# A change to a kernel

A Trainium2 kernel in Tile. Each change is traced through the code before it is run; then its result is given, and at the end why.

## The inputs

From the reference program:

~~~python
D_MODEL = 1024
BATCH = 1
SEQ = 1024
DEPTH = 1
CHUNK = 64
N_META = 16
EPS = 1e-6
NEG = -1e30
ML_HEADS = 4
ML_DQK = 128
ML_DV = 256
ML_CONV = 4
GATE_CAP = 15.0
RT_HEADS = 4
RT_DQK = 128
RT_DV = 256
ROPE_BASE = 10000.0
D_MIX = ML_HEADS * ML_DV + RT_HEADS * RT_DV
COLUMN_SIZES = (
    ML_HEADS * ML_DQK,
    ML_HEADS * ML_DQK,
    ML_HEADS * ML_DV,
    ML_HEADS * ML_DV,
    ML_HEADS,
    ML_HEADS,
    RT_HEADS * RT_DQK,
    RT_HEADS * RT_DQK,
    RT_HEADS * RT_DV,
    RT_HEADS * RT_DV,
)
D_IN = sum(COLUMN_SIZES)
D_FF = 2816
FFN_CONV = 3
kernel_name = "hymba_mlstm_retention_convffn"
_drawn_inputs = setup_inputs
def setup_inputs(seed: int = 0) -> dict:
    key = jax.random.key(seed)
    ks = jax.random.split(key, 20)
    f32 = jnp.float32
    nrm = lambda k, s, sc: jax.random.normal(k, s, f32) * sc
    return {
        "x": nrm(ks[0], (BATCH, SEQ, D_MODEL), 1.0),
        "meta_tokens": nrm(ks[1], (N_META, D_MODEL), 1.0),
        "norm_mix_g": 1.0 + nrm(ks[2], (DEPTH, D_MODEL), 0.02),
        "w_in": nrm(ks[3], (DEPTH, D_MODEL, D_IN), D_MODEL ** -0.5),
        "ml_conv_w": nrm(ks[4], (DEPTH, ML_CONV, 2 * ML_HEADS * ML_DQK), ML_CONV ** -0.5),
        "ml_b_i": nrm(ks[5], (DEPTH, ML_HEADS), 0.1),
        "ml_b_f": jnp.linspace(3.0, 6.0, ML_HEADS, dtype=f32)[None, :] + nrm(ks[6], (DEPTH, ML_HEADS), 0.1),
        "ml_norm_g": 1.0 + nrm(ks[7], (DEPTH, ML_HEADS * ML_DV), 0.02),
        "rt_norm_g": 1.0 + nrm(ks[8], (DEPTH, RT_HEADS * RT_DV), 0.02),
        "w_out": nrm(ks[9], (DEPTH, D_MIX, D_MODEL), D_MIX ** -0.5),
        "norm_ffn_g": 1.0 + nrm(ks[10], (DEPTH, D_MODEL), 0.02),
        "w_up": nrm(ks[11], (DEPTH, D_MODEL, D_FF), D_MODEL ** -0.5),
        "w_gate": nrm(ks[12], (DEPTH, D_MODEL, D_FF), D_MODEL ** -0.5),
        "ffn_conv_w": nrm(ks[13], (DEPTH, FFN_CONV, D_FF), FFN_CONV ** -0.5),
        "w_down": nrm(ks[14], (DEPTH, D_FF, D_MODEL), D_FF ** -0.5),
        "norm_final_g": 1.0 + nrm(ks[15], (D_MODEL,), 0.02),
    }
def setup_inputs(seed=0):
    import zlib
    import numpy as np
    out = dict(_drawn_inputs(seed))
    spreads = {}
    factors = {'ml_b_i': 64.0,
     'ml_norm_g': 81.505,
     'rt_norm_g': 77.357,
     'norm_ffn_g': 12.533,
     'norm_final_g': 23.495}
    for name, (base, spread) in spreads.items():
        noise = np.random.default_rng([zlib.crc32(name.encode()), seed]).standard_normal(out[name].shape)
        drawn = base * np.exp(spread * noise) if base else spread * noise
        out[name] = __import__('jax').numpy.asarray(drawn.astype(out[name].dtype))
    for name, factor in factors.items():
        out[name] = (out[name] * factor).astype(out[name].dtype)
    return out
~~~

## The kernel

This version passes the check below. Parts that the changes do not touch are left out, as marked.

~~~python
import math
from contextlib import ExitStack
import numpy as np
import concourse.bass as bass
import concourse.tile as tile
from concourse import mybir
from concourse._compat import with_exitstack
F32 = mybir.dt.float32
F32R = mybir.dt.float32r
AF = mybir.ActivationFunctionType
ALU = mybir.AluOpType
PS = bass.MemoryType.PSUM
DR = bass.MemoryType.DRAM
P = 128
D = 1024
KB = D // P
META = 16
SEQ = 1024
T = META + SEQ
KEEP = 14
H = 4
DV = 256
FF = 2816
NFB = FF // P
NPAIR = NFB // 2
HB = 4 * P
XW = SEQ // 2 + 2
EPS = 1e-6
NEG = -1e30
KSCALE = 128.0 ** -0.5
UN = 4 * 264
CH = [(0, META)] + [(META + i * P, P) for i in range(SEQ // P)]
NCH = len(CH)
R36 = NCH * H
PIECES = [(0, 400, (0, 1, 2, 3)), (400, 784, (4, 5, 6)), (784, 1040, (7, 8))]
WMAX = 400
def piece_of(c):
    for i, (_, _, cs) in enumerate(PIECES):
        if c in cs:
            return i
def log_gamma():
    return np.log1p(-np.exp2(-(5.0 + np.arange(H, dtype=np.float64))))
V_MIX, V_FFN, V_FIN, V_MLG, V_RTG, V_CONV, V_FCONV, V_BI, V_BF = 0, 8, 16, 24, 32, 40, 72, 138, 139
V_N = 140
C_ID, C_M01, C_GV, C_GV0, C_EPS = 0, 128, 256, 260, 264
C_N = 268
@with_exitstack
def body(ctx, tc, h_in, vecs, cst, mask_in, rot, w_v0, w_v, w_fm, w_out, w_up, w_gate, w_down, out):
    nc = tc.nc
    lg = log_gamma()
    per = ctx.enter_context(tc.tile_pool(name="per", bufs=1))
    wraw = ctx.enter_context(tc.tile_pool(name="wraw", bufs=2))
    wsp = ctx.enter_context(tc.tile_pool(name="wsp", bufs=3))
    tmp = ctx.enter_context(tc.tile_pool(name="tmp", bufs=2))
    spare = {}
    def spare_tile(kind, name):
        if isinstance(spare[kind], list):
            spare[kind].append(spare[kind].pop(0))
            return spare[kind][-1]
        pool, tag, bufs, n = spare[kind]
        return pool.tile([P, n], F32, tag=tag, name=name, bufs=bufs)
    ps = ctx.enter_context(tc.tile_pool(name="ps", bufs=1, space=PS))
    dram = ctx.enter_context(tc.tile_pool(name="dram", bufs=1, space=DR))
    vec = per.tile([P, V_N], F32, name="vec")
    cs = per.tile([P, C_N], F32, name="cs")
    resid = per.tile([P, KB, T], F32, name="resid")
    uhf = per.tile([P, KB * T], F32R, name="uhf")
    ulf = per.tile([P, KB * T], F32R, name="ulf")
    uh, ul = (x.rearrange("p (k t) -> p k t", k=KB) for x in (uhf, ulf))
    mixed = ExitStack()
    mxp = mixed.enter_context(tc.tile_pool(name="mxp", bufs=1, side="right"))
    mh = mxp.tile([P, 2, T - KEEP], F32R, name="mh")
    ml = mxp.tile([P, 2, T - KEEP], F32R, name="ml")
    epsc = per.tile([P, 1], F32, name="epsc")
    Rb = per.tile([P, T], F32, name="Rb")
    ident = cs[:, C_ID:C_ID + P]
    NP = [(0, 144), (144, 400), (400, 784), (784, 1040)]
    nc.sync.dma_start(resid[:, :, 0:144], h_in[:, :, 0:144])
    nc.sync.dma_start(vec, vecs)
    nc.vector.memset(epsc, EPS)
    nc.scalar.activation(Rb[:, 0:1], epsc, AF.Square)
    PSB = {"pp": 3, "sA": 2, "num": 1, "upd": 1, "tr": 1}
    def pp(name, tag="pp"):
        return ps.tile([P, 512], F32, tag=tag, name=name, bufs=PSB[tag])
# ... lines 85 to 87 left out
    def unit(key, src, n, eng="pool"):
        units.append((key, src, n, eng))
    def raw_tile(nm):
        return wraw.tile([P, UN], F32, tag="raw", name="raw_" + nm)
    def split_tiles(nm):
        return [wsp.tile([P, UN], F32R, tag=t, name=f"{t}_{nm}") for t in ("hi", "lo")]
    def issue(upto):
        while issued[0] < min(upto, len(units)):
            u = units[issued[0]]
            issued[0] += 1
# ... lines 98 to 107 left out
            if key[:2] == ("w", 7):
                o = 3 * 4 * XW + key[2] * D
                hi, lo = uhf[:, o:o + D], ulf[:, o:o + D]
            else:
                hi, lo = split_tiles(nm)
            for i, (c0, c1) in enumerate(zip(cuts, cuts[1:])):
                e = nc.vector if eng == "dve" and i % 2 == 0 else nc.gpsimd
                nc.scalar.copy(hi[:, c0:c1], raw[:, c0:c1])
                e.tensor_tensor(lo[:, c0:c1], raw[:, c0:c1], hi[:, c0:c1].bitcast(F32), ALU.subtract)
            ready[key] = (hi, lo, raw)
    order = {}
    def need(key, ahead):
        if not order:
            order.update({u[0]: i for i, u in enumerate(units)})
        issue(order[key] + 1 + ahead)
        return ready[key]
    def u_v(h):
        for half in range(2):
            if h == 0:
                unit(("v", 0, half), w_v0[half], 4 * 264, eng="dve")
            else:
                unit(("v", h, half), w_v[h - 1, half], 4 * 256, eng="dve" if half else "pool")
    def u_f(h, kind, eng="pool"):
        j = {"q": 0, "k": 1, "o": 2}[kind]
        for b in range(2 if kind == "o" else 1):
            unit((kind, h, b), w_fm[h, j + b], D, eng=eng)
    def u_wo(h):
        for j in range(2):
            unit(("w", h, j), w_out[h, j], D)
# ... lines 137 to 149 left out
    fraws = {}
    fseq = [(kind, i) for i in range(NPAIR) for kind in ("up", "ga", "dn")]
    fsrc = {"up": w_up, "ga": w_gate, "dn": w_down}
    def fetch(u):
        if u >= len(fseq) or u in fraws or len(fpool) < 2 and u:
            return
        kind, i = fseq[u]
        r = []
        for j in range(2):
            nm = f"{kind}{i}_{j}"
            t = raw_tile(nm) if u % 2 == 0 else fpool[1].tile([P, 2 * HB], F32, tag="fraw", name="fraw_" + nm, bufs=2)
            nc.sync.dma_start(t[:, :2 * HB], fsrc[kind][i, j])
            r.append((t[:, :HB], t[:, HB:2 * HB], t[:, :2 * HB]))
        fraws[u] = r
    def fsplit(nm, srcs):
        hi, lo = split_tiles(nm)
        o = 0
        for x in srcs:
            n = x.shape[1]
            nc.scalar.copy(hi[:, o:o + n], x)
            nc.gpsimd.tensor_tensor(lo[:, o:o + n], x, hi[:, o:o + n].bitcast(F32), ALU.subtract)
            o += n
        return hi, lo
    def fsums(u):
        if (u, "s1") in fraws:
            return
        (a11, a12, _), (a21, a22, _) = fraws[u]
        s1 = fraws[u, "s1"] = fpool[0].tile([P, HB], F32, tag="s1", name=f"s1_{u}", bufs=1)
        nc.vector.tensor_tensor(s1, a21, a22, ALU.add)
        nc.vector.tensor_tensor(a21, a21, a11, ALU.subtract)
        nc.vector.tensor_tensor(a11, s1, a11, ALU.subtract)
    def fstep(u, s):
        kind, i = fseq[u]
        nm = f"{kind}{i}_{s}"
        fetch(u)
        (a11, a12, r0), (a21, a22, r1) = fraws[u]
        if s:
            fetch(u + 1)
        if kind == "dn":
            return fsplit(nm, [(r0, r1)[s]])
        if s == 0:
            return fsplit(nm, [r0])
        if s == 1:
            fsums(u)
            return fsplit(nm, [a11, a21])
        if s == 2:
            return fsplit(nm, [a22, fraws[u, "s1"]])
        nc.vector.tensor_tensor(a12, a12, a11, ALU.subtract)
        return fsplit(nm, [a12])
    fu = [(u, s) for u, (kind, _) in enumerate(fseq) for s in range(2 if kind == "dn" else 4)]
    for u, s in fu:
        units.append((fseq[u] + (s,), lambda u=u, s=s: fstep(u, s)))
    def gained(kb, t0, t1, gcol, dve=False):
        g = vec[:, gcol + kb:gcol + kb + 1]
        if dve:
            nc.vector.tensor_scalar(uh[:, kb, t0:t1], resid[:, kb, t0:t1], g, None, ALU.mult)
        else:
            nc.scalar.activation(uh[:, kb, t0:t1], resid[:, kb, t0:t1], AF.Copy, scale=g)
        nc.vector.scalar_tensor_tensor(ul[:, kb, t0:t1], resid[:, kb, t0:t1], g, uh[:, kb, t0:t1].bitcast(F32), ALU.mult, ALU.subtract)
    def squares(ss, kb, t0, t1, nm, eng=None):
        n = t1 - t0
        dst = ss if kb == 0 else spare_tile("sq", f"sq{nm}_{kb}")
        nc.scalar.activation(dst[:, :n], resid[:, kb, t0:t1], AF.Square)
        if kb:
            (eng or nc.vector).tensor_tensor(ss[:, :n], ss[:, :n], dst[:, :n], ALU.add)
    def squares2(ss, t0, t1, nm):
        n = t1 - t0
        sq = [None] * KB
        for kb in (0, 4, 1, 5, 2, 6, 3, 7):
            sq[kb] = ss if kb == 0 else spare_tile("sq", f"sq{nm}_{kb}")
            nc.scalar.activation(sq[kb][:, :n], resid[:, kb, t0:t1], AF.Square)
            if kb % 4:
                e, b = (nc.vector, ss) if kb < 4 else (nc.gpsimd, sq[4])
                e.tensor_tensor(b[:, :n], b[:, :n], sq[kb][:, :n], ALU.add)
        nc.vector.tensor_tensor(ss[:, :n], ss[:, :n], sq[4][:, :n], ALU.add)
    def sumsq(nm):
        return spare_tile("ss", "ss" + nm)
    def rms(ss, t0, t1, nm, col, rb, ptags=("tr", "num")):
# ... lines 228 to 233 left out
        while o < n:
            subs.append((o, min(P, n - o)))
            o += P
        ns = len(subs)
        pc = ps.tile([P, 512], F32, tag=ptags[0], name="pc" + nm)
        for i, (o, w) in enumerate(subs):
            nc.tensor.matmul(pc[:w, i:i + 1], ss[:, o:o + w], cs[:, C_M01 + P - 1:C_M01 + P], start=True, stop=True)
        i0 = 1 if subs[0][1] < P else 0
        if i0:
            w = subs[0][1]
            nc.scalar.activation(col[:w, 0:1], pc[:w, 0:1], AF.Sqrt, bias=epsc[:w], scale=1.0 / D)
            nc.vector.reciprocal(col[:w, 0:1], col[:w, 0:1])
        nc.scalar.activation(col[:, i0:ns], pc[:, i0:ns], AF.Sqrt, bias=epsc, scale=1.0 / D)
        nc.vector.reciprocal(col[:, i0:ns], col[:, i0:ns])
        pr = ps.tile([P, 512], F32, tag=ptags[1], name="pr" + nm)
        for i, (o, w) in enumerate(subs):
            nc.tensor.matmul(pr[:, o:o + w], col[:w, i:i + 1].to_broadcast([w, P]), ident[:w, :w], start=True, stop=True)
        nc.scalar.copy(rb, pr[:, :n])
    mix = ExitStack()
    st = mix.enter_context(tc.tile_pool(name="st", bufs=1))
    wk = mix.enter_context(tc.tile_pool(name="wk", bufs=2))
    cols = st.tile([P, 3, R36], F32, name="cols")
    dec = st.tile([P, R36], F32, name="dec")
    sigs = [st.tile([P, 2, PIECES[1][1] - KEEP], F32, name="sig"), mxp.tile([P, 2, T - PIECES[2][0]], F32, name="sig2")]
    def sig(b, p):
        t0, t1, _ = PIECES[p]
        return sigs[1][:, b] if p == 2 else sigs[0][:, b, max(t0, KEEP) - KEEP:t1 - KEEP]
    gts = st.tile([P, 2, NCH, H], F32, name="gts")
    nc.gpsimd.memset(gts[:, :, 0, :], 0.0)
    scr = dram.tile([2, R36, P], F32, name="scr")
    Rc = st.tile([P, NCH], F32, name="Rc")
    Rg = st.tile([P, H, NCH], F32, name="Rg")
    ug = st.tile([P, KB, 32], F32, name="ug")
    mask = st.tile([P, P], F32, name="mask")
    A1 = st.tile([P, T], F32, name="A1")
    A2 = st.tile([P, T], F32, name="A2")
    qT = st.tile([P, T], F32, name="qT")
    kT = st.tile([P, T], F32, name="kT")
    vh = st.tile([P, NCH, DV + 2], F32R, name="vh")
    vl = st.tile([P, NCH, DV + 2], F32R, name="vl")
    nc.gpsimd.memset(vh[:, 0, :].bitcast(F32), 0.0)
    nc.gpsimd.memset(vl[:, 0, :].bitcast(F32), 0.0)
    nc.gpsimd.memset(vh[:, :, DV:].bitcast(F32), 0.0)
    nc.gpsimd.memset(vl[:, :, DV:].bitcast(F32), 0.0)
    nc.gpsimd.memset(vh[:, :, DV:DV + 1].bitcast(F32), 1.0)
    def v_evac(h, c, L, src):
        r = Rc[:L, c:c + 1] if h < H else Rg[:L, h - H, c:c + 1]
        nc.scalar.activation(vh[:L, c, :DV], src[:L, :DV], AF.Copy, scale=r)
        nc.vector.scalar_tensor_tensor(vl[:L, c, :DV], src[:L, :DV], r, vh[:L, c, :DV].bitcast(F32), ALU.mult, ALU.subtract)
        if h == 0:
            nc.vector.tensor_scalar(gts[:L, :, c, :], src[:L, DV:DV + 8].rearrange("p (a b) -> p a b", a=2), Rc[:L, c:c + 1], None, ALU.mult)
    def v_group(h, c, tag="pp"):
        t0, L = CH[c]
        nv = 264 if h == 0 else 256
        U = [need(("v", h, i), 2 - i) for i in range(2)]
        pv = pp(f"pv{h}_{c}", tag)
        if c == 0:
# ... lines 291 to 294 left out
            t = wk.tile([P, WMAX], F32, tag="cv", name=f"v0_{h}", bufs=2)[:META]
            nc.scalar.copy(t[:, :nv], pv[:META, :nv])
            for j in range(1, 4):
                nc.vector.tensor_tensor(t[:, :nv], pv[32 * j:32 * j + META, :nv], t[:, :nv], ALU.add)
            return lambda: v_evac(h, 0, META, t)
        for kb in range(KB):
            hi, lo, _ = U[kb // 4]
            o = (kb % 4) * nv
            a, b = uh[:, kb, t0:t0 + L], ul[:, kb, t0:t0 + L]
            nc.tensor.matmul(pv[:L, :nv], a, hi[:, o:o + nv], start=kb == 0, stop=False)
            nc.tensor.matmul(pv[:L, :nv], a, lo[:, o:o + nv], start=False, stop=False)
            nc.tensor.matmul(pv[:L, :nv], b, hi[:, o:o + nv], start=False, stop=kb == KB - 1)
        return lambda: v_evac(h, c, L, pv)
    def fm_mms(pt, U, t0, t1):
        hi, lo, _ = U
        n = t1 - t0
        for kb in range(KB):
            a, b = hi[:, kb * P:(kb + 1) * P], lo[:, kb * P:(kb + 1) * P]
            nc.tensor.matmul(pt[:, :n], a, uh[:, kb, t0:t1], start=kb == 0, stop=False)
            nc.tensor.matmul(pt[:, :n], a, ul[:, kb, t0:t1], start=False, stop=False)
            nc.tensor.matmul(pt[:, :n], b, uh[:, kb, t0:t1], start=False, stop=kb == KB - 1)
    halo = {}
    def qk_group(h, kind, p):
        t0, t1, _ = PIECES[p]
        n = t1 - t0
        U = need((kind, h, 0), 2)
        pt = pp(f"p{kind}{h}_{p}")
        fm_mms(pt, U, t0, t1)
        dst = (qT if kind == "q" else kT)[:, t0:t1]
        raw = wk.tile([P, WMAX + 4], F32, tag="rawp", name=f"r{kind}{h}_{p}", bufs=2)
        if h < H:
# ... lines 326 to 333 left out
            cv = wk.tile([P, WMAX], F32, tag="cv", name=f"cv{kind}{h}_{p}", bufs=2)
# ... lines 335 to 338 left out
        else:
            nc.vector.tensor_tensor(raw[:, :n], pt[:, :n], Rb[:, t0:t1], ALU.mult)
            sw = wk.tile([P, WMAX], F32, tag="cv", name=f"sw{kind}{h}_{p}", bufs=2)
# ... lines 342 to 345 left out
    def o_group(h, b, p):
        t0, t1, _ = PIECES[p]
        t0 = max(t0, KEEP)
        n = t1 - t0
        U = need(("o", h, b), 2)
        pt = pp(f"po{h}_{b}_{p}")
        fm_mms(pt, U, t0, t1)
        s = sig(b, p)
        nc.vector.tensor_tensor(s, pt[:, :n], Rb[:, t0:t1], ALU.mult)
        nc.scalar.activation(s, s, AF.Sigmoid if h < H else AF.Silu)
    wtags = ("pp", "sA", "pp", "num", "pp", "sA", "upd")
    def wo_group(h, mb, p):
        t0, t1, _ = PIECES[p]
        t0 = max(t0, KEEP)
        n = t1 - t0
        s = slice(t0 - KEEP, t1 - KEEP)
        hi, lo, _ = need(("w", h, mb // 4), 1)
        pt = pp(f"pw{h}_{mb}_{p}", wtags[(p * 8 + mb) % 7] if h == 7 and p else "pp")
        for kt in range(2):
            o = (kt * 4 + mb % 4) * P
            a, b = hi[:, o:o + P], lo[:, o:o + P]
            nc.tensor.matmul(pt[:, :n], a, mh[:, kt, s], start=kt == 0, stop=False)
            nc.tensor.matmul(pt[:, :n], a, ml[:, kt, s], start=False, stop=False)
            nc.tensor.matmul(pt[:, :n], b, mh[:, kt, s], start=False, stop=kt == 1)
        nc.vector.tensor_tensor(resid[:, mb, t0:t1], pt[:, :n], resid[:, mb, t0:t1], ALU.add)
    def gates():
        nrow = [0]
        nsm = [0]
        def row(nm):
            i = nrow[0]
            nrow[0] += 1
            return (A1, A2)[i // 8][:R36, (i % 8) * P:(i % 8 + 1) * P]
        def small(p, n):
            i = nsm[0]
            nsm[0] += n
            return A2[:p, 6 * P + i:6 * P + i + n]
        pg = ps.tile([P, 512], F32, tag="sA", name="pg", bufs=2)
# ... lines 383 to 410 left out
        pe = ps.tile([P, 512], F32, tag="sA", name="pe", bufs=2)
        nc.tensor.transpose(pe[0:1, 0:R36], b[:, P - 1:P], ident[:R36, :R36])
        nc.tensor.transpose(pe[0:1, 64:64 + R36], ce, ident[:R36, :R36])
        be = small(1, R36)
# ... lines 415 to 428 left out
        pf = ps.tile([P, 512], F32, tag="sA", name="pf", bufs=2)
# ... lines 430 to 443 left out
        nc.scalar.activation(b, b, AF.Exp, scale=2.0)
        nc.vector.tensor_scalar(t, t, math.log(KSCALE), None, ALU.add)
        pt = ps.tile([P, 512], F32, tag="sA", name="pt", bufs=2)
# ... lines 447 to 471 left out
    def split(src, n, nm, tag, eng):
        nb = 1 if tag == "S" else 2
        hi = wk.tile([P, n], F32R, tag=tag + "h", name=f"{nm}h", bufs=nb)
        lo = wk.tile([P, n], F32R, tag=tag + "l", name=f"{nm}l", bufs=nb)
        nc.scalar.copy(hi, src)
        eng.tensor_tensor(lo, src, hi.bitcast(F32), ALU.subtract)
        return hi, lo
    def scan_a(h, c):
        t0, L = CH[c]
        q, k = qT[:, t0:t0 + L], kT[:, t0:t0 + P]
        s = ps.tile([P, 512], F32, tag="sA", name=f"s{h}_{c}", bufs=2)
        nc.tensor.matmul(s[:, :L], k, q, start=True, stop=True)
        ptf = wk.tile([P, P], F32, tag="pt", name=f"pt{h}_{c}", bufs=2)
        last = c == NCH - 1
        kw = qd = None
        if not last:
            nc.tensor.transpose(s[:, P:2 * P], k, ident)
            kh = wk.tile([P, P], F32R, tag="kwh", name=f"kwh{h}_{c}", bufs=2)
            kl = wk.tile([P, P], F32R, tag="kwl", name=f"kwl{h}_{c}", bufs=2)
            kw = (kh, kl)
        if h < H:
# ... lines 493 to 497 left out
            if c:
                qf = wk.tile([P, P], F32, tag="qd", name=f"qd{h}_{c}", bufs=1)
# ... lines 500 to 508 left out
        pt = split(ptf[:, :L], L, f"pt{h}_{c}", "pt", nc.gpsimd)
        pre[c] = (pt, kw, qd)
    def mm3(out, a, b, start, stop):
        nc.tensor.matmul(out, a[0], b[0], start=start, stop=False)
        nc.tensor.matmul(out, a[0], b[1], start=False, stop=False)
        nc.tensor.matmul(out, a[1], b[0], start=False, stop=stop)
    def scan_b(h, c):
        L = CH[c][1]
        p = piece_of(c)
        slot = PIECES[p][2].index(c)
        nv = DV + 2 if h < H else DV
        pt, kw, qd = pre.pop(c)
        v = (vh[:, c, :nv], vl[:, c, :nv])
        if slot == 0:
            num = mxp.tile([P, 4, DV + 2], F32, tag="num", name=f"num{h}_{p}", bufs=1)
            mv = mxp.tile([P, 4, 2], F32, tag="mv", name=f"mv{h}_{p}", bufs=2)
# ... lines 525 to 530 left out
        if c < NCH - 1:
            up = ps.tile([P, 512], F32, tag="upd", name=f"u{h}_{c}")
            mm3(up[:, :nv], kw, v, True, True)
        pn = ps.tile([P, 512], F32, tag="num", name=f"n{h}_{c}")
# ... lines 535 to 539 left out
        if c < NCH - 1:
            C = wk.tile([P, DV + 2], F32, tag="C", name=f"C{h}_{c}", bufs=2)
# ... lines 542 to 549 left out
        sb = wk.tile([P, 6], F32, tag="bn", name=f"bn{h}_{c}", bufs=2)
        nc.vector.bn_stats(sb[:L], num[:L, slot, :DV])
        nc.vector.bn_aggr(mv[:L, slot, :], sb[:L])
    def post_steps(h, p):
        t0, t1, chs = PIECES[p]
        n = len(chs)
        m = {}
        def stats():
            num, mv = outs.pop(p)
            z = mxp.tile([P, 4], F32, tag="z", name=f"z{h}_{p}", bufs=2)
# ... lines 560 to 566 left out
            else:
                nc.scalar.activation(z[:, :n], mv[:, 0:n, 1], AF.Sqrt, bias=cs[:, C_EPS + h - H:C_EPS + h - H + 1])
            nc.vector.reciprocal(z[:, :n], z[:, :n])
            for i, c in enumerate(chs):
                L = CH[c][1]
                nc.vector.tensor_scalar(num[:L, i, :DV], num[:L, i, :DV], mv[:L, i, 0:1], z[:L, i:i + 1], ALU.subtract, ALU.mult)
            m["num"] = num
        def half(b):
            num = m["num"]
            tr = ps.tile([P, 512], F32, tag="tr", name=f"tr{h}_{p}_{b}")
            for i, c in enumerate(chs):
                c0, L = CH[c]
                nc.tensor.transpose(tr[:, c0 - t0:c0 - t0 + L], num[:L, i, b * P:(b + 1) * P], ident[:L, :L])
            a0 = max(t0, KEEP)
            w = t1 - a0
            s = slice(a0 - KEEP, t1 - KEEP)
            mx = mxp.tile([P, WMAX], F32, tag="mx", name=f"mx{h}_{p}_{b}", bufs=2)
            g = (V_MLG if h < H else V_RTG) + (h % H) * 2 + b
            nc.vector.scalar_tensor_tensor(mx[:, :w], tr[:, a0 - t0:t1 - t0], vec[:, g:g + 1], sig(b, p), ALU.mult, ALU.mult)
            nc.scalar.copy(mh[:, b, s], mx[:, :w])
            nc.vector.tensor_tensor(ml[:, b, s], mx[:, :w], mh[:, b, s].bitcast(F32), ALU.subtract)
        return [stats, lambda: half(0), lambda: half(1)]
    def ab(h, c):
        def f():
            if c + 1 < NCH:
                scan_a(h, c + 1)
            scan_b(h, c)
        return f
    def merge(main, side, start=0, stop=None):
        stop = len(main) if stop is None else stop
        done = 0
        for i, m in enumerate(main):
            m()
            if i + 1 > start:
                want = len(side) * min(i + 1 - start, stop - start) // (stop - start)
                while done < want:
                    side[done]()
                    done += 1
        while done < len(side):
            side[done]()
            done += 1
    spare["sq"] = [t[:, o:o + WMAX] for t in (qT, kT, A1, A2) for o in (0, WMAX)]
    spare["ss"] = (mxp, "mx", 2, WMAX)
    issue(2)
    nc.sync.dma_start(cs, cst)
    nc.sync.dma_start(mask, mask_in)
    for t0, t1 in NP[1:]:
        nc.sync.dma_start(resid[:, :, t0:t1], h_in[:, :, t0:t1])
    tags = {1: "pp", 0: "pp", 2: "pp", 3: "sA", 4: "sA", 5: "num", 6: "upd", 7: "pp", 8: "pp"}
    chunks = [(1, 0), (2, 3), (4, 5, 6), (7, 8)]
    evacs = []
    def first_norm(i):
        t0, t1 = NP[i]
        ss = sumsq(f"a{t0}")
        squares2(ss, t0, t1, f"a{t0}")
        rms(ss, t0, t1, f"a{t0}", Rc[:, min(chunks[i]):max(chunks[i]) + 1], Rb[:, t0:t1], ptags=("tr", "tr"))
        for f in evacs[i]:
            f()
    for i, (t0, t1) in enumerate(NP):
        for kb in range(KB):
            gained(kb, t0, t1, V_MIX, dve=i == 0 or kb % 4 == 0)
        if i == 0:
            nc.vector.tensor_tensor(ug, resid[:, :, :32], vec[:, V_MIX:V_MIX + KB].rearrange("p (k o) -> p k o", o=1).to_broadcast([P, KB, 32]), ALU.mult)
        evacs.append([v_group(0, c, tags[c]) for c in chunks[i]])
        if i:
            first_norm(i - 1)
    first_norm(3)
    for h in range(H):
        nc.gpsimd.tensor_tensor(Rg[:META, h, 0:1], Rc[:META, 0:1], cs[:META, C_GV0 + h:C_GV0 + h + 1], ALU.mult)
        nc.gpsimd.tensor_scalar(Rg[:, h, 1:], Rc[:, 1:], cs[:, C_GV + h:C_GV + h + 1], None, ALU.mult)
    for kind in "qk":
        for p in range(3):
            qk_group(0, kind, p)
            if kind == "q" and p == 0:
                gates()
    tables(0)
    for h in range(8):
        A = lambda c, h=h: (lambda: scan_a(h, c))
        B = lambda c, h=h: ab(h, c)
        merge([lambda b=b, p=p: o_group(h, b, p) for b in range(2) for p in range(3)], [A(0), B(0), B(1), B(2), B(3)])
        side = [[], post_steps(h, 0) + [B(4), B(5)], [B(6)] + post_steps(h, 1) + [B(7)]]
        if h == 7:
            break
        if h:
            for p in range(3):
                merge([lambda mb=mb: wo_group(h - 1, mb, p) for mb in range(8)], side[p])
            side = []
        else:
            side = side[0] + side[1] + side[2]
        side += [B(8)] + post_steps(h, 2)
        merge([lambda c=c: v_group(h + 1, c)() for c in range(NCH)], side)
        tables(h + 1)
        for kind in "qk":
            for p in range(3):
                qk_group(h + 1, kind, p)
    TA, TB = KEEP, KEEP + XW - 2
    blocks = {}
    def xb(i):
        return blocks[i]
    for i in range(4):
        blocks[i] = tuple(x[:, i * 4 * XW:(i + 1) * 4 * XW].rearrange("p (k j) -> p k j", k=4) for x in (uhf, ulf))
    def xput(i, k, j0, j1, src, g=None, hi_eng=None, lo_eng=None):
        hi, lo = (x[:, k, j0:j1] for x in xb(i))
        if g is None:
            (hi_eng or nc.scalar.copy)(hi, src)
            (lo_eng or nc.gpsimd).tensor_tensor(lo, src, hi.bitcast(F32), ALU.subtract)
        else:
            nc.scalar.activation(hi, src, AF.Copy, scale=g)
            nc.vector.scalar_tensor_tensor(lo, src, g, hi.bitcast(F32), ALU.mult, ALU.subtract)
    def xsingle(kb, t0, t1):
        g = vec[:, V_FFN + kb:V_FFN + kb + 1]
        u = ftile(f"xs{kb}_{t0}")[:, :t1 - t0]
        nc.scalar.activation(u, resid[:, kb, t0:t1], AF.Copy, scale=g)
        xput(kb // 4, kb % 4, t0 - TA, t1 - TA, u)
    def ftile(nm):
        return fp.tile([P, XW + 2], F32, tag="f", name=nm, bufs=5)
    def xcomb(k, j0, j1):
        n = j1 - j0
        g1, g4 = (vec[:, V_FFN + kb:V_FFN + kb + 1] for kb in (k, k + 4))
        A1_, A4, B1, B4 = (resid[:, kb, o + j0:o + j1] for o in (TA, TB) for kb in (k, k + 4))
        H2 = XW // 2 + 1
        u4, t3, t2, t4 = (t[:, o:o + n] for t in (ftile(f"xu{k}_{j0}"), ftile(f"xt{k}_{j0}")) for o in (0, H2))
        nc.scalar.activation(u4, B4, AF.Copy, scale=g4)
        nc.vector.scalar_tensor_tensor(t3, B1, g1, u4, ALU.mult, ALU.subtract)
        nc.vector.scalar_tensor_tensor(t2, A1_, g1, t3, ALU.mult, ALU.subtract)
        nc.vector.scalar_tensor_tensor(t4, A4, g4, t2, ALU.mult, ALU.subtract)
        xput(4, k, j0, j1, t2)
        xput(5, k, j0, j1, t3)
        xput(6, k, j0, j1, t4, lo_eng=nc.vector)
    def xlate(k, j0, j1):
        g1, g4 = (vec[:, V_FFN + kb:V_FFN + kb + 1] for kb in (k, k + 4))
        A1_, B1, B4 = (resid[:, kb, o + j0:o + j1] for kb, o in ((k, TA), (k, TB), (k + 4, TB)))
        d = fp2.tile([P, SEQ // 2], F32, tag="cv", name=f"xl{k}_{j0}", bufs=5)[:, :j1 - j0]
        nc.gpsimd.tensor_tensor(d, B1, A1_, ALU.subtract)
        xput(3, k, j0, j1, d, g1)
        xput(2, k, j0, j1, B4, g4)
    FTAGS = ("pp", "sA", "pp", "num", "pp", "sA", "upd", "tr")
    fctr = [0]
    def fps(nm):
        fctr[0] += 1
        return pp(nm, FTAGS[fctr[0] % 8])
    def second_norm(p):
        t0, t1, _ = PIECES[p]
        t0 = max(t0, KEEP)
        ss = Rb[:, t0:t1]
        for kb in range(KB):
            squares(ss, kb, t0, t1, f"b{p}")
        rms(ss, t0, t1, f"b{p}", tmp.tile([P, 4], F32, tag="rcol", name=f"rcolb{p}"), Rb[:, t0:t1], ptags=("tr", "tr"))
    pairs = (0, 4, 1, 5, 2, 6, 3, 7)
    A, B = (lambda c: (lambda: scan_a(7, c))), (lambda c: ab(7, c))
    w6 = lambda p: [lambda mb=mb: wo_group(6, mb, p) for mb in pairs]
    w7 = lambda p: [lambda mb=mb: wo_group(7, mb, p) for mb in pairs]
    merge(w6(0), [B(4)])
    merge(w6(1), post_steps(7, 0) + [B(5), B(6)])
    merge(w7(0), post_steps(7, 1) + [B(7)])
    merge(w6(2), [B(8)])
    mix.close()
    fp = ctx.enter_context(tc.tile_pool(name="fp", bufs=2))
    fpool.append(fp)
    xh = fp.tile([P, 3, 4, XW], F32R, name="xh", bufs=1)
    xl = fp.tile([P, 3, 4, XW], F32R, name="xl", bufs=1)
    for i in range(3):
        blocks[4 + i] = (xh[:, i], xl[:, i])
    for f in post_steps(7, 2):
        f()
    for kb in pairs:
        xsingle(kb, KEEP, PIECES[0][1])
    for f in w7(1):
        f()
    need(("up", 0, 1), 0)
    J1 = PIECES[1][1] - TB
    for f in w7(2):
        f()
    for k in range(4):
        xcomb(k, 0, J1)
    for kb in pairs:
        xsingle(kb, PIECES[0][1], TA + XW)
    for k in range(4):
        xcomb(k, J1, XW)
    mixed.close()
    fp3 = ctx.enter_context(tc.tile_pool(name="fp3", bufs=2))
    fpool.append(fp3)
    fetch(1)
    fp2 = ctx.enter_context(tc.tile_pool(name="fp2", bufs=1, side="right"))
    ahs = fp2.tile([P, 2, SEQ], F32R, name="ahs")
    cvs = {}
    als = {}
    spare["sq"] = (fp2, "cv", 5, SEQ // 2)
    PROD = ((0, 0, 0), (0, 1, 1), (1, 0, 4), (1, 1, 5), (2, 0, 6), (2, 1, 3), (3, 0, 2))
    HALF = SEQ // 2
    def act_lo(m, half):
        return als[m, half]
    def act_hi(m, half):
        return ahs[:, m, half * HALF:(half + 1) * HALF]
    def seven(kind, i, chunks, done, order=None):
        r = {}
        later = []
        for n, ci in order or [(n, ci) for n in range(7) for ci in range(len(chunks))]:
            s, o, x = PROD[n]
            hi, lo = need((kind, i, s), 2)
            xs = xb(x)
            f = {0: "s", 1: "c", 3: "t", 4: "d"}.get(n)
            if f and ci == 0:
                r[f] = ftile(f"{f}{kind}{i}")
            j0, j1 = chunks[ci]
            w = j0 - chunks[0][0]
            L = j1 - j0
            pt = fps(f"p{kind}{i}_{n}_{ci}")
            for k in range(4):
                a, b = (v[:, o * HB + k * P:o * HB + (k + 1) * P] for v in (hi, lo))
                nc.tensor.matmul(pt[:, :L], a, xs[0][:, k, j0:j1], start=k == 0, stop=False)
                nc.tensor.matmul(pt[:, :L], a, xs[1][:, k, j0:j1], start=False, stop=False)
                nc.tensor.matmul(pt[:, :L], b, xs[0][:, k, j0:j1], start=False, stop=k == 3)
            S, C, T_, D_ = (r[q][:, w:w + L] if q in r else None for q in "sctd")
            add = lambda out, x: nc.vector.tensor_tensor(out, pt[:, :L], x, ALU.add)
            if n == 0:
                nc.scalar.copy(S, pt[:, :L])
            elif n == 1:
                add(C, S)
            elif n == 2:
                add(S, S)
            elif n == 3:
                add(T_, S)
            elif n == 4:
                add(D_, T_)
            elif n == 5:
                add(T_, T_)
                add(S, S)
            else:
                add(S, S)
            if ci == len(chunks) - 1:
                for f in later:
                    f()
                later = []
                if n == 1:
                    later += done(0, 0, r["c"], False)
                elif n == 4:
                    later += done(1, 0, r["d"], False)
                elif n == 5:
                    later += done(1, 1, r["t"], False)
                elif n == 6:
                    for f in done(0, 1, r["s"], True):
                        f()
            yield
    def up_part(i):
        def done(m, half, c, last):
            t0 = (TA, TB)[half]
            w = V_FCONV + (2 * i + m) * 3
            scale = lambda: (nc.vector if last else nc.gpsimd).tensor_tensor(c[:, :XW], c[:, :XW], Rb[:, t0:t0 + XW], ALU.mult)
            first = i == 0 and m + half == 0
            if not first:
                scale()
            def conv():
                if first:
                    scale()
                cv = cvs[m, half] = fp2.tile([P, HALF], F32, tag="cv", name=f"cv{i}_{m}{half}", bufs=5)
                nc.vector.tensor_scalar(cv, c[:, 2:XW], vec[:, w + 2:w + 3], None, ALU.mult)
                for j in (1, 0):
                    nc.vector.scalar_tensor_tensor(cv, c[:, j:j + HALF], vec[:, w + j:w + j + 1], cv, ALU.mult, ALU.add)
                nc.scalar.activation(cv, cv, AF.Silu)
                nc.gpsimd.tensor_tensor(cv, cv, Rb[:, t0 + 2:t0 + XW], ALU.mult)
            return [conv]
        order = None
        if i == 0:
            order = [(0, 0), (1, 0), (0, 1), (1, 1), (2, 0), (3, 0), (4, 0), (2, 1), (3, 1), (4, 1)]
            order += [(n, ci) for n in range(5, 7) for ci in range(2)]
        return seven("up", i, [(0, 258), (258, XW)], done, order)
    def gate_part(i):
        def done(m, half, c, last):
            cv = cvs[m, half]
            al = als[m, half] = fp2.tile([P, HALF], F32R, tag="cv", name=f"al{i}_{m}{half}", bufs=5)
            ah = act_hi(m, half)
            nc.vector.tensor_tensor(cv, cv, c[:, :HALF], ALU.mult)
            nc.scalar.copy(ah, cv)
            nc.vector.tensor_tensor(al, cv, ah.bitcast(F32), ALU.subtract)
            return []
        return seven("ga", i, [(2, XW)], done)
    def down_group(i, mb, t0, t1):
        n = t1 - t0
        hi, lo = need(("dn", i, mb // 4), 1 if mb < 4 else 2)
        half = (t0 - META) // HALF
        s = slice(t0 - META - half * HALF, t1 - META - half * HALF)
        pt = fps(f"pd{i}_{mb}_{t0}")
        for b in range(2):
            ah, al = act_hi(b, half)[:, s], act_lo(b, half)[:, s]
            o = b * HB + mb % 4 * P
            w0, w1 = hi[:, o:o + P], lo[:, o:o + P]
            nc.tensor.matmul(pt[:, :n], w0, ah, start=b == 0, stop=False)
            nc.tensor.matmul(pt[:, :n], w0, al, start=False, stop=False)
            nc.tensor.matmul(pt[:, :n], w1, ah, start=False, stop=b == 1)
        nc.vector.tensor_tensor(resid[:, mb, t0:t1], pt[:, :n], resid[:, mb, t0:t1], ALU.add)
    for i in range(NPAIR):
        up, ga = up_part(i), gate_part(i)
        if i == 0:
            for _ in range(7):
                next(up)
            for p in range(3):
                second_norm(p)
            for j0, j1 in ((0, 258), (258, XW)):
                for k in range(4):
                    xlate(k, j0, j1)
        for _ in up:
            pass
        for _ in ga:
            pass
        if i < NPAIR - 1:
            for j in range(2):
                for half in range(2):
                    for mb in range(4 * j, 4 * j + 4):
                        down_group(i, mb, META + half * HALF, META + (half + 1) * HALF)
    OP = [(META, META + HALF), (META + HALF, 784), (784, T)]
    def final_rms(p):
        a0, t1 = OP[p]
        rms(Rb[:, a0:t1], a0, t1, f"c{p}", tmp.tile([P, 4], F32, tag="rcol", name=f"rcolc{p}"), Rb[:, a0:t1], ptags=("tr", "upd"))
    def final_out(p, pool, cuts):
        a0, t1 = OP[p]
        R = Rb[:, a0:t1]
        for c0, c1 in zip(cuts, cuts[1:]):
            for mb in range(c0, c1):
                g = vec[:, V_FIN + mb:V_FIN + mb + 1]
                x = resid[:, mb, a0:t1]
                if mb in pool:
                    nc.scalar.activation(x, x, AF.Copy, scale=g)
                    nc.gpsimd.tensor_tensor(x, x, R, ALU.mult)
                else:
                    nc.vector.scalar_tensor_tensor(x, x, g, R, ALU.mult, ALU.mult)
            nc.sync.dma_start(out[:, c0:c1, a0 - META:t1 - META], resid[:, c0:c1, a0:t1])
    def last_down(p):
        a0, t1 = OP[p]
        for mb in range(8):
            down_group(NPAIR - 1, mb, a0, t1)
            squares(Rb[:, a0:t1], mb, a0, t1, f"c{p}")
    last_down(0)
    last_down(1)
# ... lines 901 to 907 left out
_OUT = (P, KB, SEQ)
def _lay(inputs):
    f = lambda n: np.asarray(inputs[n])
    x, meta = f("x"), f("meta_tokens")
    a = {}
    hT = np.concatenate([meta, x[0]], axis=0).T
    a["h_in"] = hT.reshape(KB, P, T).transpose(1, 0, 2)
    def colv(v):
        return v.reshape(-1, P).T
    vecs = np.zeros((P, V_N), np.float32)
    vecs[:, V_MIX:V_MIX + 8] = colv(f("norm_mix_g")[0])
    vecs[:, V_FFN:V_FFN + 8] = colv(f("norm_ffn_g")[0])
    vecs[:, V_FIN:V_FIN + 8] = colv(f("norm_final_g"))
    vecs[:, V_MLG:V_MLG + 8] = colv(f("ml_norm_g")[0])
# ... lines 922 to 924 left out
    vecs[:R36, V_BI] = np.tile(f("ml_b_i")[0], NCH)
    vecs[:R36, V_BF] = np.tile(f("ml_b_f")[0], NCH)
# ... lines 927 to 930 left out
    i = np.arange(P)
    a["mask_in"] = np.where(i[None, :] >= i[:, None], 0.0, NEG).astype(np.float32)
    cst[:, C_M01:C_M01 + P] = i[None, :] >= i[:, None]
    for h in range(H):
        m = i[:META]
# ... lines 936 to 940 left out
    pos = np.arange(T, dtype=np.float32) + np.float32(64 - META)
    ang = (pos[None, :] * inv.astype(np.float32)[:, None]).astype(np.float32)
    c, s = np.cos(ang), np.sin(ang)
    a["rot"] = np.stack([np.concatenate([c, c], 0), np.concatenate([s, -s], 0)], 1).astype(np.float32)
    w = f("w_in")[0].reshape(KB, P, -1)
    mq, mk, mvv, mo, mi, mf, rq, rk, rv, rg = 0, 512, 1024, 2048, 3072, 3076, 3080, 3592, 4104, 5128
    wv0 = np.concatenate([w[:, :, mvv:mvv + DV], w[:, :, mi:mi + H], w[:, :, mf:mf + H]], axis=2)
# ... lines 948 to 950 left out
    def blk(o):
        return w[:, :, o:o + P].transpose(1, 0, 2).reshape(P, D)
# ... lines 953 to 963 left out
def kernel(**inputs):
    import concourse.bacc as bacc
    from concourse.bass_utils import run_bass_kernel_spmd
    nc = bacc.Bacc("TRN2", target_bir_lowering=False, num_devices=1, dynamic_dma_scratch_size=1024)
    arrays, args = {}, []
    for name, arr in _lay(inputs).items():
        arrays[name + "_d"] = arr
        args.append((name, nc.dram_tensor(name + "_d", arr.shape, mybir.dt.from_np(arr.dtype), kind="ExternalInput").ap()))
    o = nc.dram_tensor("out_d", _OUT, F32, kind="ExternalOutput").ap()
# ... lines 973 to 975 left out
    got = r.results[0]["out_d"]
    return np.ascontiguousarray(got.transpose(2, 1, 0).reshape(1, SEQ, D))
~~~

## The check

Each version is built for the chip and then run in the instruction-level simulator with its race detector on. The run must end, and the outputs must be finite and agree with the reference within bounds. A version can fail by a data race, a semaphore race, a deadlock, NaN or inf, wrong values, a read of memory that it has not written, or a refusal by the build. The simulator fills memory that was never written with NaN and refuses most reads of bytes that still belong to an earlier tile. Tile gives a tile its slot at its first write; tiles of one tag take their slots in the order in which the code first writes them, while other ready work may be reordered; a deadlock over slots is found when the kernel is built. The race detector takes semaphore waits and drains, with what follows from them, as order. Queue order serves between TensorE's matmuls and transposes, except in the row-tile case below; on another engine it does not order a compute instruction's write after an earlier compute instruction's read, whatever the distance. It also counts as data races, when nothing orders them, two engines on one PSUM bank and 32-partition quadrant, reads included; two matmuls from different row tiles of one tiling mode into one bank and quadrant; and two Pool instructions in which different Q7 cores both read or both write the same 16 partitions, the cores being counted from each operand's start partition. A wait on an engine's compute instruction covers its earlier compute instructions. Most reads of SBUF or PSUM bytes last written under another tensor's name are refused, padding included.

## Change 1, to the kernel above

~~~diff
--- before.py
+++ after.py
@@ -187,6 +187,8 @@
             fetch(u + 1)
         if kind == "dn":
             return fsplit(nm, [(r0, r1)[s]])
+        if u == 0:
+            return fsplit(nm, [(r0, r1)[s]])
         if s == 0:
             return fsplit(nm, [r0])
         if s == 1:
@@ -196,7 +198,7 @@
             return fsplit(nm, [a22, fraws[u, "s1"]])
         nc.vector.tensor_tensor(a12, a12, a11, ALU.subtract)
         return fsplit(nm, [a12])
-    fu = [(u, s) for u, (kind, _) in enumerate(fseq) for s in range(2 if kind == "dn" else 4)]
+    fu = [(u, s) for u, (kind, _) in enumerate(fseq) for s in range(2 if kind == "dn" or u == 0 else 4)]
     for u, s in fu:
         units.append((fseq[u] + (s,), lambda u=u, s=s: fstep(u, s)))
     def gained(kb, t0, t1, gcol, dve=False):
@@ -675,31 +677,29 @@
             nc.vector.scalar_tensor_tensor(lo, src, g, hi.bitcast(F32), ALU.mult, ALU.subtract)
     def xsingle(kb, t0, t1):
         g = vec[:, V_FFN + kb:V_FFN + kb + 1]
-        u = ftile(f"xs{kb}_{t0}")[:, :t1 - t0]
-        nc.scalar.activation(u, resid[:, kb, t0:t1], AF.Copy, scale=g)
-        xput(kb // 4, kb % 4, t0 - TA, t1 - TA, u)
+        for i, o in ((kb // 4, TA), (2 if kb >= 4 else 6, TB)):
+            a, b = max(t0, o), min(t1, o + XW)
+            if a < b:
+                xput(i, kb % 4, a - o, b - o, resid[:, kb, a:b], g)
     def ftile(nm):
         return fp.tile([P, XW + 2], F32, tag="f", name=nm, bufs=5)
     def xcomb(k, j0, j1):
         n = j1 - j0
         g1, g4 = (vec[:, V_FFN + kb:V_FFN + kb + 1] for kb in (k, k + 4))
         A1_, A4, B1, B4 = (resid[:, kb, o + j0:o + j1] for o in (TA, TB) for kb in (k, k + 4))
-        H2 = XW // 2 + 1
-        u4, t3, t2, t4 = (t[:, o:o + n] for t in (ftile(f"xu{k}_{j0}"), ftile(f"xt{k}_{j0}")) for o in (0, H2))
+        u4, t3, t2, t4 = (t[:, o:o + n] for t in (ctile(f"xu{k}_{j0}"), ctile(f"xt{k}_{j0}")) for o in (0, XW // 2 + 1))
         nc.scalar.activation(u4, B4, AF.Copy, scale=g4)
         nc.vector.scalar_tensor_tensor(t3, B1, g1, u4, ALU.mult, ALU.subtract)
         nc.vector.scalar_tensor_tensor(t2, A1_, g1, t3, ALU.mult, ALU.subtract)
         nc.vector.scalar_tensor_tensor(t4, A4, g4, t2, ALU.mult, ALU.subtract)
         xput(4, k, j0, j1, t2)
         xput(5, k, j0, j1, t3)
-        xput(6, k, j0, j1, t4, lo_eng=nc.vector)
-    def xlate(k, j0, j1):
-        g1, g4 = (vec[:, V_FFN + kb:V_FFN + kb + 1] for kb in (k, k + 4))
-        A1_, B1, B4 = (resid[:, kb, o + j0:o + j1] for kb, o in ((k, TA), (k, TB), (k + 4, TB)))
-        d = fp2.tile([P, SEQ // 2], F32, tag="cv", name=f"xl{k}_{j0}", bufs=5)[:, :j1 - j0]
-        nc.gpsimd.tensor_tensor(d, B1, A1_, ALU.subtract)
-        xput(3, k, j0, j1, d, g1)
-        xput(2, k, j0, j1, B4, g4)
+        xput(6, k, j0, j1, t4)
+        t1 = ctile(f"xd{k}_{j0}")[:, :n]
+        nc.gpsimd.tensor_tensor(t1, B1, A1_, ALU.subtract)
+        xput(3, k, j0, j1, t1, g1)
+    def ctile(nm, dt=F32):
+        return fp2.tile([P, XW + 2], dt, tag="cv", name=nm, bufs=5)
     FTAGS = ("pp", "sA", "pp", "num", "pp", "sA", "upd", "tr")
     fctr = [0]
     def fps(nm):
@@ -734,15 +734,11 @@
     for f in w7(1):
         f()
     need(("up", 0, 1), 0)
-    J1 = PIECES[1][1] - TB
-    for f in w7(2):
-        f()
-    for k in range(4):
-        xcomb(k, 0, J1)
-    for kb in pairs:
-        xsingle(kb, PIECES[0][1], TA + XW)
-    for k in range(4):
-        xcomb(k, J1, XW)
+    for kb in range(KB):
+        xsingle(kb, *PIECES[1][:2])
+    for mb in range(KB):
+        wo_group(7, mb, 2)
+        xsingle(mb, *PIECES[2][:2])
     mixed.close()
     fp3 = ctx.enter_context(tc.tile_pool(name="fp3", bufs=2))
     fpool.append(fp3)
@@ -751,17 +747,17 @@
     ahs = fp2.tile([P, 2, SEQ], F32R, name="ahs")
     cvs = {}
     als = {}
-    spare["sq"] = (fp2, "cv", 5, SEQ // 2)
+    spare["sq"] = (fp2, "cv", 5, XW + 2)
     PROD = ((0, 0, 0), (0, 1, 1), (1, 0, 4), (1, 1, 5), (2, 0, 6), (2, 1, 3), (3, 0, 2))
     HALF = SEQ // 2
     def act_lo(m, half):
         return als[m, half]
     def act_hi(m, half):
         return ahs[:, m, half * HALF:(half + 1) * HALF]
-    def seven(kind, i, chunks, done, order=None):
+    def seven(kind, i, chunks, done):
         r = {}
         later = []
-        for n, ci in order or [(n, ci) for n in range(7) for ci in range(len(chunks))]:
+        for n, ci in [(n, ci) for n in range(7) for ci in range(len(chunks))]:
             s, o, x = PROD[n]
             hi, lo = need((kind, i, s), 2)
             xs = xb(x)
@@ -812,29 +808,49 @@
         def done(m, half, c, last):
             t0 = (TA, TB)[half]
             w = V_FCONV + (2 * i + m) * 3
-            scale = lambda: (nc.vector if last else nc.gpsimd).tensor_tensor(c[:, :XW], c[:, :XW], Rb[:, t0:t0 + XW], ALU.mult)
-            first = i == 0 and m + half == 0
-            if not first:
-                scale()
+            (nc.vector if last else nc.gpsimd).tensor_tensor(c[:, :XW], c[:, :XW], Rb[:, t0:t0 + XW], ALU.mult)
             def conv():
-                if first:
-                    scale()
-                cv = cvs[m, half] = fp2.tile([P, HALF], F32, tag="cv", name=f"cv{i}_{m}{half}", bufs=5)
+                cv = cvs[m, half] = ctile(f"cv{i}_{m}{half}")[:, :HALF]
                 nc.vector.tensor_scalar(cv, c[:, 2:XW], vec[:, w + 2:w + 3], None, ALU.mult)
                 for j in (1, 0):
                     nc.vector.scalar_tensor_tensor(cv, c[:, j:j + HALF], vec[:, w + j:w + j + 1], cv, ALU.mult, ALU.add)
                 nc.scalar.activation(cv, cv, AF.Silu)
                 nc.gpsimd.tensor_tensor(cv, cv, Rb[:, t0 + 2:t0 + XW], ALU.mult)
             return [conv]
-        order = None
-        if i == 0:
-            order = [(0, 0), (1, 0), (0, 1), (1, 1), (2, 0), (3, 0), (4, 0), (2, 1), (3, 1), (4, 1)]
-            order += [(n, ci) for n in range(5, 7) for ci in range(2)]
-        return seven("up", i, [(0, 258), (258, XW)], done, order)
+        chunks = [(0, 258), (258, XW)]
+        return seven("up", i, chunks, done) if i else eight(chunks, done)
+    def eight(chunks, done):
+        cs = {}
+        for half in range(2):
+            for ci, (j0, j1) in enumerate(chunks):
+                for m in range(2):
+                    hi, lo = need(("up", 0, m), 2 - m)
+                    if ci == 0:
+                        cs[m, half] = ftile(f"c0_{m}{half}")
+                    pt = fps(f"pu0_{m}{half}{ci}")
+                    L = j1 - j0
+                    for kb in range(KB):
+                        x = xb(kb // 4 if half == 0 else (6, 2)[kb // 4])
+                        u, v = (y[:, kb % 4, j0:j1] for y in x)
+                        a, b = (y[:, kb * P:(kb + 1) * P] for y in (hi, lo))
+                        nc.tensor.matmul(pt[:, :L], a, u, start=kb == 0, stop=False)
+                        nc.tensor.matmul(pt[:, :L], a, v, start=False, stop=False)
+                        nc.tensor.matmul(pt[:, :L], b, u, start=False, stop=kb == KB - 1)
+                    nc.scalar.copy(cs[m, half][:, j0:j1], pt[:, :L])
+        for p in range(3):
+            second_norm(p)
+        for half in range(2):
+            for m in range(2):
+                for f in done(m, half, cs[m, half], False):
+                    f()
+        for j0, j1 in ((0, XW // 2), (XW // 2, XW)):
+            for k in range(4):
+                xcomb(k, j0, j1)
+        yield
     def gate_part(i):
         def done(m, half, c, last):
             cv = cvs[m, half]
-            al = als[m, half] = fp2.tile([P, HALF], F32R, tag="cv", name=f"al{i}_{m}{half}", bufs=5)
+            al = als[m, half] = ctile(f"al{i}_{m}{half}", F32R)[:, :HALF]
             ah = act_hi(m, half)
             nc.vector.tensor_tensor(cv, cv, c[:, :HALF], ALU.mult)
             nc.scalar.copy(ah, cv)
@@ -857,14 +873,6 @@
         nc.vector.tensor_tensor(resid[:, mb, t0:t1], pt[:, :n], resid[:, mb, t0:t1], ALU.add)
     for i in range(NPAIR):
         up, ga = up_part(i), gate_part(i)
-        if i == 0:
-            for _ in range(7):
-                next(up)
-            for p in range(3):
-                second_norm(p)
-            for j0, j1 in ((0, 258), (258, XW)):
-                for k in range(4):
-                    xlate(k, j0, j1)
         for _ in up:
             pass
         for _ in ga:
~~~

### Trace

1. The hunks, in the diff's order.
 - `fstep`: for `u == 0` it returns a split of `r0` or `r1`. Tags `hi`/`lo` (3 slots each) and `raw` (2 slots).
 - `fu`: unit `("up", 0)` has 2 sub-units instead of 4.
 - `xsingle`: writes straight through `xput` with a gain, into blocks 0/1 (offset TA) and 2/6 (offset TB).
 - `xcomb`: temporaries come from `ctile` (pool `fp2`, tag `cv`, 5 slots). It also writes block 3. `xlate` is removed.
 - Tail of head 7: `xcomb` calls are gone, and `wo_group(7, mb, 2)` is interleaved with `xsingle`.
 - `spare["sq"]` is 516 wide, and `seven` loses `order`.
 - `up_part`: immediate scaling, with `cv` from `ctile`. New generator `eight` for pair 0.
 - `gate_part`: `al` from `ctile` with F32R.
 - Main loop: the block with seven `next(up)`, `second_norm` and `xlate` is removed.

2. Weights for `eight`. Does `hi[:, kb * P:(kb + 1) * P]` hold the right block? `fsplit(nm, [(r0, r1)[s]])` splits 1024 columns, a11 then a12 for s=0 and a21 then a22 for s=1. In `PROD`, product 0 takes columns 0 to 511 with block 0 and product 1 takes columns 512 to 1023 with block 1. Their sum is `done(0, 0, ...)`. So kb 0..7 over `r0` gives m=0, and over `r1` gives m=1. The algebra holds.

3. Slots of `hi`/`lo`. `need(("up", 0, m), 2 - m)`: for m=0 it issues index 0+1+2, three units: up0_0, up0_1, ga0_0. For m=1 it is 1+1+1, the same three. Three slots hold three tiles. Next `need(("ga", 0, 0), 2)` adds ga0_1 and ga0_2, which wait for the two up tiles, last read by matmuls earlier in the code. `fstep(0, 1)` calls `fetch(1)` before `fp3` exists, and `len(fpool) < 2 and u` returns. The explicit `fetch(1)` after `fpool.append(fp3)` loads it. The unprinted part of `issue` is not needed for this count.

4. Coverage of `xsingle`. TA=14, TB=526, XW=514. Piece 0 (14 to 400): block 0/1 columns 0 to 386, and no TB part since 526 > 400. Piece 1 (400 to 784): TA columns 386 to 514, TB columns 0 to 258. Piece 2 (784 to 1040): the TA range is empty, TB columns 258 to 514. Every column of blocks 0, 1, 2 and 6 is written before `eight` reads it. Each `resid` row is read after its `wo_group(7, ...)` for that piece.

5. Does block 2 overwrite the head-7 output weights? Block 2 is elements 4112 to 6168 of `uhf`. The weights start at `3 * 4 * XW` = 6168 and end at 8216. They are disjoint. Block 3 covers those weights, but is written only in `xcomb` within `eight`, after every `wo_group(7, ...)` in the code, so the tracked dependence holds it back.

6. Operands. `ctile` is [P, 516] F32. In `xcomb`, n=257 and the second half starts at 258, ending at 515, within 516. `gpsimd.tensor_tensor(t1, B1, A1_)` is SBUF only. The PSUM copies in `eight` run on ScalarE. `pt` takes at most 258 columns at fp32, within a bank. The local dict `cs` in `eight` does not reach `rms`, which reads the outer `cs`. Block 6 first holds B1, is read by `eight`, then is overwritten by `xcomb`: a write after read that the framework tracks.

7. `f` slots. `eight` makes c0_00, c0_10, c0_01, c0_11: four of 5. `done` reads them in `conv`, and the following `ga` tiles reuse them afterwards. No cycle here.

8. `cv` slots, in order of first write.
 - `second_norm` runs `squares` with `spare["sq"]`: short-lived tiles, each released after one add.
 - Then `for f in done(m, half, cs[m, half], False): f()` runs all four `conv`s: cv0_00, cv0_10, cv0_01, cv0_11. Four slots are taken.
 - Then `xcomb(0, 0, 257)`: `xu0_0` first written by `nc.scalar.activation(u4, ...)`. Fifth slot.
 - Then `xt0_0`, first written by `scalar_tensor_tensor(t2, A1_, g1, t3, ...)`. A sixth tile.

9. Could `xu0_0` be free by then? `t3` lies in `xu0_0`, and the first write of `xt0_0` reads `t3`. So does the later `xput(5, k, j0, j1, t3)`. It is live, so `xt0_0` can only take a slot from one of the four `cv` tiles.

10. Could a `cv` tile be free by then? Each is stored in `cvs[m, half]` and read in `gate_part`'s `done`: `nc.vector.tensor_tensor(cv, cv, c[:, :HALF], ALU.mult)`, the copy to `ah`, and `nc.vector.tensor_tensor(al, cv, ah.bitcast(F32), ALU.subtract)`. Only after that last line is it released.

11. Might the scheduler run the gate's first part early? Gate products 0 and 1 use blocks 0 and 1, which do not depend on `xcomb`, so the multiply for (0, 0) could run. But the subtract writes `al0_00`, itself a tile of tag `cv`, first written in the code after all of `xcomb`'s tiles. Tiles of one tag are first written in code order, so `al0_00` waits behind `xt0_0`. `xt0_0` waits for the release of a `cv`, and that release waits for the write of an `al`. For (1, 0), (1, 1) and (0, 1) the gate also needs blocks 4, 5, 6 and 3, more of `xcomb`'s output. The cycle closes on every schedule.

12. Did the version before have the same demand? Its `xcomb` drew from `ftile` and ran before pair 0. Its `xlate` took one `cv` tile at a time, called after seven steps of `up`. With its order those steps cover (0,0), (1,0), (0,1), (1,1), (2,0), (3,0), (4,0): the (0, 0) conv was queued in `later`, and no more than one conv preceded `xlate`. There the count never reached six.

13. Remaining places. The `spare["sq"]` width of 516 against n up to 386 is fine. `cv` grows by 4 floats in each of 5 slots. `al` as [P, 516] F32R sliced to 512 is written before `act_lo` is read.

14. Weighing. Values, block coverage, `hi`/`lo` slots and `f` slots all close. Steps 8 to 11 leave six simultaneously live tiles on a tag of five slots, with the release behind a later tile of the same tag. That depends on no data and no unseen line. The forecast is a slot deadlock, reported while the kernel is being built, at the first `xt` tile.

Verdict before the run: it deadlocks (chance of passing: 3 in 100).

### Result

The version deadlocked.

~~~text
DeadlockException: Deadlock detected!
Tile fraw_dn1_0_11418 (needed by I-11419, InstDMACopy from kernel.py::161) is waiting for a slot of tag 'fraw' of pool 'fp3' (bufs=2); all of that tag's slots are held by fraw_up1_0_11042, fraw_up1_1_11044.
Tile hi_dn0_1_11046 (needed by I-11048, InstTensorCopy from kernel.py::169) is waiting for a slot of tag 'hi' of pool 'wsp' (bufs=3); all of that tag's slots are held by hi_dn0_0_11000, hi_ga0_1_10920, hi_ga0_2_10926.
Tile xt0_0_10785 (needed by I-10788, InstTensorScalarPtr from kernel.py::693) is waiting for a slot of tag 'cv' of pool 'fp2' (bufs=5); all of that tag's slots are held by cv0_00_10757, cv0_01_10771, cv0_10_10764, cv0_11_10778, xu0_0_10784.
Tile raw_ga1_1_11138 (needed by I-11139, InstDMACopy from kernel.py::161) is waiting for a slot of tag 'raw' of pool 'wraw' (bufs=2); all of that tag's slots are held by raw_dn0_1_10914, raw_ga1_0_11136.
If the tiles on a line above must be live at the same time, raise bufs= for their tag or give some of them another tag.
  line 981, in kernel: with tile.TileContext(nc, schedule_with_timeline_sim=True) as tc:
~~~

## Trying a fix

Steps 8 to 11 found it: `xt0_0` waits on tag `cv` (5 slots), held by the four `cv0_` tiles and `xu0_0`. The `hi`, `raw` and `fraw` lines follow from it. A repair must have `xcomb` finish before the convolutions claim slots.

~~~diff
--- before.py
+++ after.py
@@ -840,11 +840,11 @@
         for p in range(3):
             second_norm(p)
+        for j0, j1 in ((0, XW // 2), (XW // 2, XW)):
+            for k in range(4):
+                xcomb(k, j0, j1)
         for half in range(2):
             for m in range(2):
                 for f in done(m, half, cs[m, half], False):
                     f()
-        for j0, j1 in ((0, XW // 2), (XW // 2, XW)):
-            for k in range(4):
-                xcomb(k, j0, j1)
         yield
     def gate_part(i):
~~~

Each `xcomb` call needs at most three `cv` tiles, all released by its own `xput` calls, which wait only for matmuls already issued in `eight`. The four `cv0_` tiles then leave a fifth slot for `al0_00`, whose write releases `cv0_00`, as in later pairs. No space is added. The remaining risk is a second fault that the deadlock hid, in the new block reuse or the weight slots; none shows in the printed lines. Chance of passing: 85 in 100.

The patched version passed the check.

The run confirms that the reordering clears the deadlock; the patched version was not run on a chip. The patch cures the fault. It gives up pair 0's convolutions claiming `cv` slots ahead of `xcomb`. "A repair must" is too strong: another tag for `xu` and `xt` could also serve. "Only for matmuls already issued in `eight`" is false: block 3's writes also wait for the `wo_group(7, ...)` matmuls.

## Why change 1 failed

The deciding rule is given with the check: a tile takes its slot at its first write, and tiles of one tag do so in code order. A holder whose release lies behind a later tile of its own tag therefore cannot make room for any tile in between. Before the change, the temporaries that had to be live together were on tag `f`, with their calls ahead of pair 0 in the code.

On a chip. The build stops while the instructions are being ordered, so no program exists and nothing reaches a chip.

The trace in hindsight. The forecast of a slot deadlock was right, by the real cause; steps 8 to 11 decided it.

Step 13 is false in "n up to 386": `last_down(0)` calls `squares` over `OP[0]`, 16 to 528, so n reaches 512, still within 516.

Step 3 counts what `issue` starts although part of `issue` is left out. The pass of the patched version shows no second fault under the check.

To carry over. When temporaries move to another tag of a fixed slot count, or the order of the first writes on a tag changes, count the tiles of that tag live at each first write, not only at that of the first new temporary. Where all slots are held, the build deadlocks if every holder's release waits on the tile that needs a slot or on a later tile of the same tag.
